# A change to a kernel

A Trainium2 kernel in Tile. Each change is traced through the code before it is run; then its result is given, and at the end why.

## The inputs

From the reference program:

~~~python
D_MODEL = 2048
BATCH = 1
SEQ = 256
DEPTH = 2
HEAD_DIM = 128
ROPE_THETA = 500000.0
ROPE_DIM = HEAD_DIM // 4
N_MEM = 256
X_HEADS = 4
MOBA_HEADS = 8
MOBA_BLOCK = 256
MOBA_TOPK = 3
MOBA_QCHUNK = 32
NSA_HEADS = 8
NSA_GROUPS = 2
NSA_CMP_LEN = 32
NSA_CMP_STRIDE = 16
NSA_SEL_LEN = 64
NSA_TOPK = 16
NSA_WINDOW = 512
NSA_QCHUNK = 64
WIN_QBLOCK = 128
RET_HEADS = 8
RET_DK = 256
RET_DV = 512
RET_CHUNK = 128
RET_THETA = 10000.0
D_FF = 5632
CONV_WIDTH = 3
N_EVEN = (DEPTH + 1) // 2
N_ODD = DEPTH // 2
RMS_EPS = 1e-6
NEG = -1e30
FORCE = 1e9
AB_SIZES = (MOBA_HEADS * HEAD_DIM,) * 3 + (NSA_HEADS * HEAD_DIM,) + (NSA_GROUPS * HEAD_DIM,) * 6 + (NSA_HEADS * 3,)
AB_COLS = sum(AB_SIZES)
C_SIZES = (RET_HEADS * RET_DK,) * 2 + (RET_HEADS * RET_DV,) * 2
C_COLS = sum(C_SIZES)
kernel_name = 'hybrid_moba_nsa_retention_convffn'
~~~

The reference program's inputs, by name, type and shape:

~~~text
x: float32 [1, 256, 2048]
mem: float32 [1, 256, 2048]
positions: int32 [1, 256]
norm_mix: float32 [2, 2048]
norm_cross: float32 [2, 2048]
norm_ffn: float32 [2, 2048]
norm_mem: float32 [2048]
norm_final: float32 [2048]
w_in_ab: float32 [1, 2048, 5656]
cmp_pe_k: float32 [1, 32, 128]
cmp_w1_k: float32 [1, 4096, 128]
cmp_w2_k: float32 [1, 128, 128]
cmp_pe_v: float32 [1, 32, 128]
cmp_w1_v: float32 [1, 4096, 128]
cmp_w2_v: float32 [1, 128, 128]
w_out_ab: float32 [1, 2048, 2048]
w_in_c: float32 [1, 2048, 12288]
ret_gn: float32 [1, 8, 512]
w_out_c: float32 [1, 4096, 2048]
w_q_x: float32 [2, 2048, 512]
w_kv_x: float32 [2, 2048, 1024]
w_o_x: float32 [2, 512, 2048]
w_up: float32 [2, 2048, 11264]
conv_w: float32 [2, 3, 11264]
conv_b: float32 [2, 11264]
w_down: float32 [2, 5632, 2048]
~~~

## The kernel

This version passes the check below.

~~~python
from contextlib import ExitStack
from collections import deque
from itertools import chain
import numpy as np
import concourse.bass as bass
import concourse.tile as tile
from concourse import mybir
from concourse._compat import with_exitstack
from concourse.masks import make_identity
F32 = mybir.dt.float32
F32R = mybir.dt.float32r
BF16 = mybir.dt.bfloat16
I32 = mybir.dt.int32
AF = mybir.ActivationFunctionType
ALU = mybir.AluOpType
AX = mybir.AxisListType
P = 128
S = 256
D = 2048
ND = D // P
EPS = 1e-6
NEG = -1e30
D_FF = 5632
NFF = D_FF // P
RET_HEADS = 8
FFN_CHUNKS = (6, 6, 8, 8, 8, 8)
MAGIC = 12582912.0
PAR, PAR_END = {}, 0
for _name, _n in (("mix", 32), ("cross", 32), ("mem", 16), ("ffn", 32), ("gn", 32), ("pe_k", 32),
                  ("pe_v", 32), ("conv0", 352), ("conv1", 352)):
    PAR[_name] = (PAR_END, PAR_END + _n)
    PAR_END += _n
def cols(c0, c1, n):
    return [(c, n) for c in range(c0, c1, n)]
WIDTHS = {
    "w_in_ab": cols(0, 2048, 256) + cols(2048, 3072, 512) + cols(3072, 5376, 256) + [(5376, 280)],
    "w_in_c": cols(0, 4096, 256) + cols(4096, 12288, 512),
    "w_up": cols(0, 2 * D_FF, 256),
    "w_q_x": cols(0, 512, 256),
    "w_kv_x": cols(0, 512, 256) + [(512, 512)],
    "w_out_ab": cols(0, D, 512),
    "w_out_c": cols(0, D, 512),
    "w_o_x": cols(0, D, 512),
    "w_down": cols(0, D, 512),
}
PI_IN = 3.1415925
def pieces(value, n, bits, top):
    out, rest, q = [], float(value), float(top)
    for _ in range(n):
        p = np.floor(rest / q) * q
        out.append(float(p))
        rest -= p
        q /= 2.0**bits
    out.append(float(np.float32(rest)))
    return out
@with_exitstack
def hybrid_kernel(ctx: ExitStack, tc: tile.TileContext, a, out):
    nc = tc.nc
    pe, act, dve, pool = nc.tensor, nc.scalar, nc.vector, nc.gpsimd
    sb = ctx.enter_context(tc.tile_pool(name="sb", bufs=1))
    ps = ctx.enter_context(tc.tile_pool(name="ps", bufs=1, space=bass.MemoryType.PSUM))
    count = [0]
    def new(shape, dt=F32, tag=None, bufs=1):
        count[0] += 1
        name = f"t{count[0]}"
        return sb.tile(shape, dt, name=name, tag=tag or name, bufs=bufs)
    def work(shape=(P, S), tag="w", bufs=12):
        return new(list(shape), F32, tag, bufs)
    def long():
        return new([P, 512], F32, "long", 9)
    def small(n):
        return new([P, n], F32, "small", 12)
    def acc_tile():
        count[0] += 1
        return ps.tile([P, 2, 512], F32, name=f"acc{count[0]}", tag="acc", bufs=2)
    def bank():
        count[0] += 1
        return ps.tile([P, 512], F32, name=f"bank{count[0]}", tag="bank", bufs=4)
    def slab_tile():
        return new([P, 2 * S], F32R, "xs", 32)
    ident = new([P, P])
    make_identity(nc, ident)
    ones = new([P, P])
    pool.memset(ones, 1.0)
    eps = new([P, 1])
    pool.memset(eps, EPS)
    ident_bf = new([P, P], BF16)
    stack = new([P, 32])
    def raw_tile():
        return new([P, 1024], F32, "raw", 4)
    par = new([P, PAR_END])
    def load_par(eng, *names):
        c0, c1 = PAR[names[0]][0], PAR[names[-1]][1]
        eng.dma_start(par[:, c0:c1], a["par"][:, c0:c1])
    def gain(name):
        return par[:, PAR[name][0] : PAR[name][1]]
    conv = [gain(f"conv{l}").rearrange("p (i j) -> p i j", i=4) for l in range(2)]
    def slabs4(name, i, dst, eng):
        eng.dma_start(dst, a[name][:, i * 4 * S : (i + 1) * 4 * S].rearrange("p (s t) -> p s t", t=S))
    class Norm:
        def __init__(self):
            self.sq = new([P, 8], F32, "sq", 2)
        def add(self, t, g):
            junk = new([P, 512], F32, "p", 7)
            act.activation(junk, part(t, g), AF.Square, accum_out=self.sq[:, 4 * t + g : 4 * t + g + 1])
        def column(self, c=None):
            v = small(2)
            dve.tensor_reduce(v, self.sq.rearrange("p (t i) -> p t i", t=2), axis=AX.X, op=ALU.add)
            self.c = rsqrt_of(v, D, c)
            return self.c
        def row_steps(self):
            self.r = new([P, S], F32, "rstd", 2)
            self.column()
            yield
            yield
            act.activation(self.r, on_rows(self.c), AF.Copy)
    def rsqrt_col(sums, n):
        b = bank()
        for t in range(2):
            pe.matmul(b[:, t : t + 1], sums[:, t * P : (t + 1) * P], ones[:, 0:1], start=True, stop=True)
        return rsqrt_of(b[:, 0:2], n)
    def rsqrt_of(sums, n, r=None):
        v = small(2)
        dve.tensor_scalar(v, sums, 1.0 / n, EPS, op0=ALU.mult, op1=ALU.add)
        i = new([P, 2], I32, "smalli", 4)
        dve.tensor_scalar(i, v.bitcast(I32), 1, None, op0=ALU.logical_shift_right)
        r = r.bitcast(I32) if r is not None else new([P, 2], I32, "rcol", 4)
        dve.tensor_scalar(r, i, -1.0, 1597463007.0, op0=ALU.mult, op1=ALU.add)
        r = r.bitcast(F32)
        dve.tensor_scalar_mul(v, v, -0.5)
        for _ in range(3):
            q = small(2)
            dve.tensor_mul(q, r, r)
            dve.tensor_mul(q, q, v)
            dve.scalar_tensor_tensor(r, q, 1.5, r, op0=ALU.add, op1=ALU.mult)
        return r
    def on_rows(col):
        b = bank()
        for t in range(2):
            pe.matmul(b[:, t * P : (t + 1) * P], col[:, t : t + 1].to_broadcast([P, P]), ident, start=True, stop=True)
        return b[:, 0:S]
    def xhat_hi(x, h, gcol):
        act.activation(x[:, 0:S], h, AF.Copy, scale=gcol)
    def xhat_lo(x, h, gcol):
        dve.scalar_tensor_tensor(x[:, S:], h, gcol, x[:, 0:S].bitcast(F32), op0=ALU.mult, op1=ALU.subtract)
    def xhat(h, gcol):
        x = slab_tile()
        xhat_hi(x, h, gcol)
        xhat_lo(x, h, gcol)
        return x
    def split(src):
        x = slab_tile()
        act.activation(x[:, 0:S], src, AF.Copy)
        dve.tensor_sub(x[:, S:], src, x[:, 0:S].bitcast(F32))
        return x
    class Weight:
        def __init__(self, name, k, layer=0):
            self.flat, self.k = a[name][layer], k
        def part(self, s, m, c0, ncol):
            o = self.k * c0 + s * P * ncol
            return self.flat[o : o + P * m * ncol].rearrange("(p f) -> p f", p=P)
    def weights(w, s0, ns, c0, ncol):
        per = 1024 // ncol
        for r0 in range(0, ns, per):
            m = min(per, ns - r0)
            raw, hi, lo = raw_tile(), new([P, 1024], F32R, "whi", 4), new([P, 1024], F32R, "wlo", 4)
            nc.sync.dma_start(raw[:, 0 : m * ncol], w.part(s0 + r0, m, c0, ncol))
            act.activation(hi[:, 0 : m * ncol], raw[:, 0 : m * ncol], AF.Copy)
            dve.tensor_sub(lo[:, 0 : m * ncol], raw[:, 0 : m * ncol], hi[:, 0 : m * ncol].bitcast(F32))
            for i in range(m):
                yield hi[:, i * ncol : (i + 1) * ncol], lo[:, i * ncol : (i + 1) * ncol]
    def product_b(w, xs, c0, evac, s0=0, n=2):
        run(product_b_steps(weights(w, s0, len(xs), c0, 2 * P), xs, evac), n=n)
    side = deque()
    def pump(n=2):
        for g in [side[i] for i in range(min(n, len(side)))]:
            if next(g, run) is run:
                side.remove(g)
    def run(*gens, n=2):
        gens = list(gens)
        while gens:
            for g in list(gens):
                if next(g, run) is run:
                    gens.remove(g)
                pump(n)
    def product_b_steps(ws, xs, evac, step=4, n=None, turn=True):
        acc = acc_tile()
        n = n or len(xs)
        for i, k0 in enumerate(range(0, n, step)):
            ks = range(k0, min(k0 + step, n))
            parts = [next(ws) for _ in ks]
            last = ks[-1] == n - 1
            kj = [(k, j) for k in ks for j in range(2)]
            jk = [(k, j) for j in range(2) for k in ks]
            def upper(order, end):
                for k, j in order:
                    pe.matmul(acc[:, j, :], parts[k - k0][0][:, j * P : (j + 1) * P], xs[k], start=(k == 0),
                              stop=(end and k == n - 1))
            def lower(order, end):
                for k, j in order:
                    pe.matmul(acc[:, j, 0:S], parts[k - k0][1][:, j * P : (j + 1) * P], xs[k][:, 0:S], start=False,
                              stop=(end and k == n - 1))
            if turn and i % 2:
                lower(kj, False)
                upper(jk if last else kj, last)
            else:
                upper(kj, False)
                lower(jk if last else kj, last)
            if not last:
                yield
        for j in range(2):
            evac(j, acc[:, j, :])
    def product_a(w, xs, c0, ncol, evac, n=2):
        run(product_a_steps(w, xs, c0, ncol, evac), n=n)
    def product_a_steps(w, xs, c0, ncol, evac, s0=0, ws=None, n=None):
        n = n or len(xs)
        ws = ws or weights(w, s0, n, c0, ncol)
        acc = acc_tile()
        for k in range(n):
            hi, lo = next(ws)
            for t in range(2):
                o = acc[:, t, 0:ncol]
                xh = xs[k][:, t * P : (t + 1) * P]
                xl = xs[k][:, S + t * P : S + (t + 1) * P]
                pe.matmul(o, xh, hi, start=(k == 0), stop=False)
                pe.matmul(o, xh, lo, start=False, stop=False)
                pe.matmul(o, xl, hi, start=False, stop=(k == n - 1))
            if k % 2 and k < n - 1:
                yield
        for t in range(2):
            evac(t, acc[:, t, 0:ncol])
    def halves(acc):
        t = work()
        act.activation(t, acc[:, S:], AF.Copy)
        u = work()
        dve.tensor_add(u, acc[:, 0:S], t)
        return u
    def into(dst, acc, row):
        dve.tensor_mul(dst, halves(acc), row)
    res = [new([P, D]) for _ in range(2)]
    def part(t, g):
        return res[t][:, 512 * g : 512 * g + 512]
    def feed(norm, xs, gains):
        def turn(g):
            yield
            yield
            for s in range(4 * g, 4 * g + 4):
                b = bank()
                for t in range(2):
                    pe.transpose(b[:, t * P : (t + 1) * P], res[t][:, s * P : (s + 1) * P], ident)
                xs[s] = xhat(b[:, 0:S], gains[:, s : s + 1])
        def f(g):
            for t in range(2):
                norm.add(t, g)
            side.append(turn(g))
        return f
    w_ab = Weight("w_in_ab", D)
    xs_mix = []
    x_in = [long().rearrange("p (s t) -> p s t", t=S) for _ in range(ND // 2)]
    held = [[], []]
    ready = [deque(), deque()]
    first = [product_b_steps(iter(ready[i].popleft, None), xs_mix, lambda j, acc, i=i: held[i].append(halves(acc)),
                             step=2, n=ND) for i in range(2)]
    cst, cmask, tri_f, posi = new([P, 4]), new([P, 2, 16]), work((P, P)), new([P, S], I32, "w", 12)
    def load_x(p):
        nc.sync.dma_start(x_in[p].rearrange("p s t -> p (s t)"), a["x"][:, 2 * p * S : (2 * p + 2) * S])
    def load_rows(t, g):
        nc.sync.dma_start(part(t, g), a["rows"][t * P : (t + 1) * P, 512 * g : 512 * g + 512])
    engines = {mybir.EngineType.Activation, mybir.EngineType.DVE, mybir.EngineType.PE}
    with tc.manual_schedule(engines=engines):
        act.activation(new([P, 1]), eps, AF.Copy, scale=eps)
        load_par(nc.sync, "mix")
        for p in range(ND // 2):
            i, c = p // 2, slice(p % 2 * 512, p % 2 * 512 + 512)
            if p % 2 == 0:
                raws = [raw_tile() for _ in range(2)]
                his = [new([P, 1024], F32R, "whi", 4) for _ in range(2)]
                los = [new([P, 1024], F32R, "wlo", 4) for _ in range(2)]
            if p < 4:
                load_x(p)
            for q in range(2):
                if p < 4 or p % 2 == 0:
                    d = c if p < 4 else slice(0, 1024)
                    nc.sync.dma_start(raws[q][:, d], w_ab.part(4 * i, 4, 4096 + 256 * q, 256)[:, d])
            if p == 3:
                for x in range(4, 8):
                    load_x(x)
            if p in (4, 6):
                for g in range(2):
                    load_rows(p // 2 - 2, g)
            for s in (2 * p, 2 * p + 1):
                xs_mix.append(slab_tile())
                xhat_hi(xs_mix[s], x_in[p][:, s % 2, :], gain("mix")[:, s : s + 1])
            if p == 0:
                dve.tensor_copy(his[0][:, c], raws[0][:, c])
            for s in (2 * p, 2 * p + 1):
                xhat_lo(xs_mix[s], x_in[p][:, s % 2, :], gain("mix")[:, s : s + 1])
            for q in range(2):
                if p or q:
                    act.activation(his[q][:, c], raws[q][:, c], AF.Copy)
                dve.tensor_sub(los[q][:, c], raws[q][:, c], his[q][:, c].bitcast(F32))
                ready[q].extend((his[q][:, k : k + 256], los[q][:, k : k + 256]) for k in range(c.start, c.stop, 256))
            for g in first:
                next(g, None)
            if p == 3:
                for t in (cst, cmask.rearrange("p t n -> p (t n)"), tri_f, posi.bitcast(F32), gain("cross"), gain("conv0")):
                    dve.memset(t[:, 0:1], 0.0)
    col = new([P, 2])
    row = new([P, S], F32, "rstd", 2)
    kcv = [long().rearrange("p (g n) -> p g n", g=2) for _ in range(2)]
    tri = new([P, P], BF16)
    def setup_steps():
        load_par(pool, "cross", "pe_v")
        pool.dma_start(tri_f, a["c_tri"])
        dve.tensor_copy(tri, tri_f)
        dve.tensor_copy(ident_bf, ident)
        dve.tensor_reduce(stack, ident.rearrange("p (q c) -> p c q", c=32), axis=AX.X, op=ALU.add)
        pool.dma_start(cmask, a["c_cmask"])
        yield
        load_par(pool, "conv0", "conv1")
    sin_l, cos_l = {}, {}
    def angle_steps(l, posi=None):
        posi = new([P, S], I32, "w", 12) if posi is None else posi
        pool.dma_start(posi, a["positions"][0].partition_broadcast(P))
        yield
        yield
        x, y, k = work(), work(), work()
        dve.tensor_copy(k, posi)
        dve.tensor_scalar_mul(x, k, cst[:, 1 - l : 2 - l])
        for period, parts in ((two_pi * 4096, pieces(two_pi * 4096, 6, 7, 256.0)),
                              (two_pi, pieces(two_pi, 4, 7, 2.0**-4))):
            dve.tensor_scalar(k, x, 1.0 / period, MAGIC, op0=ALU.mult, op1=ALU.add)
            dve.tensor_scalar(k, k, MAGIC, None, op0=ALU.subtract)
            for i, c in enumerate(parts):
                dve.scalar_tensor_tensor(x, k, -c, x, op0=ALU.mult, op1=ALU.add)
                if i % 3 == 2:
                    yield
        dve.tensor_scalar(y, x, np.pi / 2, -two_pi, op0=ALU.is_gt, op1=ALU.mult)
        dve.scalar_tensor_tensor(y, x, np.pi / 2, y, op0=ALU.add, op1=ALU.add)
        for src, dst in ((x, sin_l), (y, cos_l)):
            dve.tensor_scalar(src, src, PI_IN, -PI_IN, op0=ALU.min, op1=ALU.max)
            dst[l] = new([P, S]) if l else new([P, S], F32, "k", 12)
            act.activation(dst[l], src, AF.Sin)
    two_pi = 2.0 * np.pi
    pool.dma_start(cst, a["c_cols"])
    def softmax(s, spans, scale=1.0, gate=None):
        p = new([P, 512], F32, "p", 7)
        nm, sm, r = small(2), small(2), small(2)
        for t, (c0, c1) in enumerate(spans):
            dve.tensor_reduce(nm[:, t : t + 1], s[:, c0:c1], axis=AX.X, op=ALU.max, negate=True)
        if scale != 1.0:
            dve.tensor_scalar_mul(nm, nm, scale)
        for t, (c0, c1) in enumerate(spans):
            act.activation(p[:, c0:c1], s[:, c0:c1], AF.Exp, bias=nm[:, t : t + 1], scale=scale,
                           accum_out=sm[:, t : t + 1])
        dve.reciprocal(r, sm)
        if gate is not None:
            dve.tensor_mul(r, r, gate)
        for t, (c0, c1) in enumerate(spans):
            dve.tensor_scalar_mul(p[:, c0:c1], p[:, c0:c1], r[:, t : t + 1])
        return p
    def transposed(p, blocks, width):
        b = bank()
        for i, (t, kb) in enumerate(blocks):
            c = t * width + kb * P
            pe.transpose(b[:, i * P : (i + 1) * P], p[:, c : c + P], ident)
        n = len(blocks) * P
        pt = new([P, 512], F32, "p", 7)
        act.activation(pt[:, 0:n], b[:, 0:n], AF.Copy)
        return pt
    CAUSAL = ((0, P), (P, 3 * P))
    def causal(q, k, gate=None):
        s = bank()
        pe.matmul(s[:, 0:P], q[:, 0:P], k[:, 0:P], start=True, stop=False)
        pe.matmul(s[:, 0:P], ident_bf, tri, start=False, stop=True)
        pe.matmul(s[:, P : 3 * P], q[:, P:], k, start=True, stop=False)
        pe.matmul(s[:, 2 * P : 3 * P], ident_bf, tri, start=False, stop=True)
        return softmax(s, CAUSAL, 1.0, gate)
    def causal_t(p):
        return transposed(p, [(0, 0), (0, 1), (0, 2)], 0)
    def pv(o, v, pt, c0, first=True, last=True):
        pe.matmul(o[:, 0:S], v[0][:, c0 : c0 + P], pt[:, 0:S], start=first, stop=False)
        pe.matmul(o[:, P:S], v[1][:, c0 : c0 + P], pt[:, S : 3 * P], start=False, stop=last)
    mem_rms = []
    def mem_part(i):
        m = raw_tile()
        nc.sync.dma_start(m, a["mem"][:, 4 * i * S : (4 * i + 4) * S])
        return m
    def mem_rms_steps():
        total = new([P, S])
        for i in range(4):
            m = mem_part(i)
            act.activation(m, m, AF.Square)
            dve.tensor_add(m[:, 0:512], m[:, 0:512], m[:, 512:])
            if i == 0:
                dve.tensor_add(total, m[:, 0:S], m[:, S : 2 * S])
            else:
                dve.tensor_add(m[:, 0:S], m[:, 0:S], m[:, S : 2 * S])
                dve.tensor_add(total, total, m[:, 0:S])
            yield
            yield
        c = new([P, 2])
        b = bank()
        for t in range(2):
            pe.matmul(b[:, t : t + 1], total[:, t * P : (t + 1) * P], ones[:, 0:1], start=True, stop=True)
        rsqrt_of(b[:, 0:2], D, c)
        yield
        yield
        act.activation(total, on_rows(c), AF.Copy)
        mem_rms.extend((total, c))
    def cross(l, xs, norm, head_done):
        scale = P**-0.5
        qt, kt = [], []
        def ev_q(j, acc):
            q = new([P, S], F32, "k", 12)
            into(q, acc, norm.r)
            qt.append(q)
        xm = []
        w_q, w_kv, w_o = Weight("w_q_x", D, l), Weight("w_kv_x", D, l), Weight("w_o_x", 512, l)
        def mem_steps():
            for i in range(4):
                m = mem_part(i)
                for s in range(4):
                    xm.append(xhat(m[:, s * S : (s + 1) * S], gain("mem")[:, 4 * i + s : 4 * i + s + 1]))
                yield
        side.extend((norm.row_steps(), mem_steps()))
        run(*[product_b_steps(weights(w_q, 0, ND, 2 * P * blk, 2 * P), xs, ev_q) for blk in range(2)], n=4)
        def ev_k(j, acc):
            k = new([P, S], F32, "k", 12)
            into(k, acc, mem_rms[0])
            kt.append(k)
        os, vs = [None] * 4, []
        def head(h):
            yield
            s = bank()
            for t in range(2):
                pe.matmul(s[:, t * S : (t + 1) * S], qt[h][:, t * P : (t + 1) * P], kt[h], start=True, stop=True)
            p = softmax(s, ((0, S), (S, 2 * S)), scale)
            yield
            yield
            yield
            pt = transposed(p, [(t, kb) for kb in range(2) for t in range(2)], S)
            while not vs:
                yield
            o = bank()
            for kb in range(2):
                pe.matmul(o[:, 0:S], vs[kb][:, h * P : (h + 1) * P], pt[:, kb * S : (kb + 1) * S], start=(kb == 0), stop=(kb == 1))
            os[h] = split(o[:, 0:S])
        for blk in range(2):
            product_b(w_kv, xm, blk * 2 * P, ev_k, n=4)
            side.extend(head(2 * blk + i) for i in range(2))
        v = [long(), long()]
        product_a(w_kv, xm, 512, 512, lambda t, acc: act.activation(v[t], acc, AF.Copy, scale=mem_rms[1][:, t : t + 1]),
                  n=4)
        vs.extend(v)
        while side:
            pump(4)
        out_product(w_o, os, 0, head_done)
    def residual(g, done=None):
        def ev(t, acc):
            dve.tensor_add(part(t, g), part(t, g), acc)
            if t and done is not None:
                done(g)
        return ev
    def out_product(w, xs, s0, done=None):
        for g in range(4):
            run(product_a_steps(w, xs, 512 * g, 512, residual(g, done), s0=s0))
    def mixer_ab(xs, row, col, kcv):
        w = w_ab
        scale = P**-0.5
        cos_k, cos_q, row_q = new([P, S], F32, "tabs", 3), new([P, S], F32, "tabs", 3), new([P, S], F32, "tabs", 3)
        sin_k = new([32, S])
        def start_steps():
            norm = Norm()
            for g in range(4):
                if g > 1:
                    for t in range(2):
                        load_rows(t, g)
            for g in range(4):
                for t in range(2):
                    norm.add(t, g)
                yield
            norm.column(col)
            yield
            act.activation(row, on_rows(col), AF.Copy)
            for i in range(2):
                for j in range(2):
                    dve.tensor_mul(kcv[i][:, j, :], held[i][j], row)
            yield from angle_steps(0, posi)
            dve.tensor_copy(cos_k, row)
            dve.tensor_mul(cos_k[0:32, :], row[0:32, :], cos_l[0][0:32, :])
            dve.tensor_scalar_mul(cos_q, cos_k, scale)
            dve.tensor_scalar_mul(row_q, row, scale)
            dve.scalar_tensor_tensor(sin_k, sin_l[0][0:32, :], cst[0:32, 2:3], row[0:32, :], op0=ALU.mult, op1=ALU.mult)
        swap = [(i + 16) % 32 for i in range(32)]
        def rotated(dst, u, isq):
            m = work()
            dve.stream_shuffle(m[0:32, :], u[0:32, :], swap)
            dve.tensor_mul(dst, u, cos_q if isq else cos_k)
            dve.scalar_tensor_tensor(m[0:32, :], m[0:32, :], scale if isq else 1.0, sin_k, op0=ALU.mult, op1=ALU.mult)
            dve.tensor_add(dst[0:32, :], dst[0:32, :], m[0:32, :])
        def block(c0, ev):
            product_b(w, xs, c0, ev)
        def compress(i, kind, t, done):
            rs = []
            for f in range(8):
                r = new([P, 512], F32, "xs", 32)
                nc.sync.dma_start(r, a["cmp_w1_" + kind][:, 512 * f : 512 * f + 512])
                rs.append(r.rearrange("p (l j) -> p l j", j=P))
                yield
            v = t.rearrange("p g (n l) -> p l g n", l=16)
            es = []
            for f in range(2):
                pe_t = gain("pe_" + kind)[:, 16 * f : 16 * f + 16]
                e = long().rearrange("p (l c) -> p l c", c=32)
                pool.memset(e[:, :, 30:32], 0.0)
                for g in range(2):
                    dve.tensor_add(e[:, :, 15 * g : 15 * g + 15], v[:, :, g, f : f + 15],
                                   pe_t.unsqueeze(2).to_broadcast([P, 16, 15]))
                es.append(e)
            hq = bank()
            w2 = new([P, P], F32, "cmp_w2", 1)
            nc.sync.dma_start(w2, a["cmp_w2_" + kind][0])
            for li in range(8):
                if li % 2 == 0:
                    yield
                for q in range(4):
                    ll = 8 * q + li
                    pe.matmul(hq[32 * q : 32 * q + 32, 0:P], es[ll // 16][:, ll % 16], rs[ll // 4][:, ll % 4, :],
                              start=(li == 0), stop=(li == 7))
            hs4 = work((P, P))
            act.activation(hs4, hq[:, 0:P], AF.Copy)
            yield
            yield
            hp = bank()
            pe.matmul(hp[:, 0:32], hs4, stack, start=True, stop=True)
            yield
            ex = small(32)
            act.activation(ex[:, 0:30], hp[:, 0:30], AF.Exp, scale=-1.0)
            dve.tensor_scalar_add(ex[:, 0:30], ex[:, 0:30], 1.0)
            dve.reciprocal(ex[:, 0:30], ex[:, 0:30])
            if kind == "k":
                hs = small(32)
                dve.tensor_mul(hs[:, 0:30], hp[:, 0:30], ex[:, 0:30])
                yield
                yield
                b = bank()
                pe.matmul(b[:, 0:30], w2, hs[:, 0:30], start=True, stop=True)
                kc = new([P, 2, 15])
                dve.tensor_copy(kc.rearrange("p g n -> p (g n)"), b[:, 0:30])
                done.append(kc)
            else:
                hss = []
                for g in range(2):
                    hs = new([P, 4, 32], F32, "cmp_hs", 2)
                    pool.memset(hs, 0.0)
                    for r in range(4):
                        dve.tensor_mul(hs[:, r, 0:15], hp[:, 15 * g : 15 * g + 15], ex[:, 15 * g : 15 * g + 15])
                    hss.append(hs)
                yield
                yield
                vcs = []
                for g in range(2):
                    b = bank()
                    pe.matmul(b[:, 0:P], hss[g].rearrange("p r n -> p (r n)"), w2, start=True, stop=True)
                    vc = new([P, P])
                    dve.tensor_copy(vc, b[:, 0:P])
                    vcs.append(vc)
                done.append(vcs)
        vs = long().rearrange("p (t c) -> p t c", t=2)
        vw = long().rearrange("p (t c) -> p t c", t=2)
        ks = [long().rearrange("p (g n) -> p g n", g=2) for _ in range(2)]
        gate = new([P, 2, 24])
        def ev_w(t, acc):
            act.activation(vw[:, t, :], acc[:, 0:256], AF.Copy, scale=col[:, t : t + 1])
            dve.tensor_scalar(gate[:, t, :], acc[:, 256:280], col[:, t : t + 1], -1.0, op0=ALU.mult, op1=ALU.mult)
        comp = []
        side.extend((start_steps(), setup_steps()))
        side.append(compress(0, "k", kcv[0], comp))
        product_a(w, xs, 4864, 256, lambda t, acc: act.activation(vs[:, t, :], acc, AF.Copy, scale=col[:, t : t + 1]))
        product_a(w, xs, 5376, 280, ev_w)
        act.activation(gate, gate, AF.Exp)
        dve.tensor_scalar_add(gate, gate, 1.0)
        dve.reciprocal(gate, gate)
        side.append(compress(1, "v", kcv[1], comp))
        block(4608, lambda j, acc: rotated(ks[0][:, j, :], halves(acc), False))
        block(5120, lambda j, acc: rotated(ks[1][:, j, :], halves(acc), False))
        gate_v = gate.rearrange("p t (h c) -> p t h c", c=3)
        def nsa_queries(g, blk, qr, qu):
            def ev(j, acc):
                u = halves(acc)
                q0 = new([P, S], F32, "k", 12)
                dve.tensor_mul(q0, u, row_q)
                q1 = new([P, S], F32, "k", 12)
                rotated(q1, u, True)
                qu.append(q0)
                qr.append(q1)
            block(3072 + (2 * g + blk) * 2 * P, ev)
        def nsa_group(g, qr, qu):
            yield
            yield
            while not comp:
                yield
            sc = bank()
            scv = sc[:, 0:128].rearrange("p (t r n) -> p t r n", t=2, r=4)
            for t in range(2):
                for r in range(4):
                    pe.matmul(scv[:, t, r, 0:15], qu[r][:, t * P : (t + 1) * P], comp[0][:, g, :], start=True, stop=True)
            e = work((P, 2, 4, 16))
            pcp = work((P, 2, 4, 32))
            pool.memset(pcp, 0.0)
            for t in range(2):
                dve.tensor_add(e[:, t, :, 0:15], scv[:, t, :, 0:15],
                               cmask[:, t, 0:15].unsqueeze(1).to_broadcast([P, 4, 15]))
            mx = small(8)
            mxv = mx.rearrange("p (t r) -> p t r", t=2)
            dve.tensor_reduce(mxv, e[:, :, :, 0:15], axis=AX.X, op=ALU.max)
            dve.tensor_scalar_max(mx, mx, -1e29)
            for t in range(2):
                dve.tensor_sub(e[:, t, :, 0:15], e[:, t, :, 0:15],
                               mxv[:, t, :].unsqueeze(2).to_broadcast([P, 4, 15]))
            act.activation(e[:, :, :, 0:15], e[:, :, :, 0:15], AF.Exp)
            sm = small(8)
            smv = sm.rearrange("p (t r) -> p t r", t=2)
            dve.tensor_reduce(smv, e[:, :, :, 0:15], axis=AX.X, op=ALU.add)
            dve.tensor_scalar_max(sm, sm, 1e-30)
            dve.reciprocal(sm, sm)
            dve.tensor_mul(smv, smv, gate_v[:, :, 4 * g : 4 * g + 4, 0])
            for t in range(2):
                dve.tensor_mul(pcp[:, t, :, 0:15], e[:, t, :, 0:15],
                               smv[:, t, :].unsqueeze(2).to_broadcast([P, 4, 15]))
            side.extend(nsa_head(g, r, qr[r]) for r in range(4))
            yield
            yield
            yield
            b = bank()
            for t in range(2):
                pe.transpose(b[:, t * P : (t + 1) * P], pcp[:, t].rearrange("p r n -> p (r n)"), ident)
            pct = work()
            dve.tensor_copy(pct, b[:, 0:S])
            pcts[g] = pct
        def nsa_head(g, r, q):
            h = 4 * g + r
            p_s = causal(q, ks[0][:, g, :], gate_v[:, :, h, 1])
            p_w = causal(q, ks[1][:, g, :], gate_v[:, :, h, 2])
            yield
            yield
            t_s = causal_t(p_s)
            yield
            t_w = causal_t(p_w)
            yield
            while len(comp) < 2:
                yield
            vc = comp[1]
            o = bank()
            pe.matmul(o[:, 0:S], vc[g][32 * r : 32 * r + 32, :], pcts[g][32 * r : 32 * r + 32, :], start=True, stop=False)
            pv(o, (vs[:, 0], vs[:, 1]), t_s, g * P, first=False, last=False)
            pv(o, (vw[:, 0], vw[:, 1]), t_w, g * P, first=False)
            os[8 + h] = split(o[:, 0:S])
        def moba_head(i, q, k, v):
            yield
            yield
            p = causal(q, k)
            yield
            yield
            t = causal_t(p)
            yield
            o = bank()
            pv(o, v, t, (i % 4) * P)
            os[i] = split(o[:, 0:S])
        os, pcts = [None] * 16, {}
        for g in range(2):
            qr, qu = [], []
            for blk in range(2):
                nsa_queries(g, blk, qr, qu)
            side.append(nsa_group(g, qr, qu))
        for quad in range(2):
            v = [long(), long()]
            product_a(w, xs, 2048 + quad * 512, 512,
                      lambda t, acc: act.activation(v[t], acc, AF.Copy, scale=col[:, t : t + 1]))
            for pair in range(2):
                i0 = 4 * quad + 2 * pair
                qs, kk = [], []
                def evq(j, acc):
                    q = new([P, S], F32, "k", 12)
                    rotated(q, halves(acc), True)
                    qs.append(q)
                def evk(j, acc):
                    k = new([P, S], F32, "k", 12)
                    rotated(k, halves(acc), False)
                    kk.append(k)
                block(i0 * P, evq)
                block(1024 + i0 * P, evk)
                side.extend(moba_head(i0 + j, qs[j], kk[j], v) for j in range(2))
        order = list(range(8, 16)) + list(range(0, 8))
        return order, os
    def ffn(l, xs, norm, done):
        side.append(norm.row_steps())
        cp = conv[l]
        w_up, w_down = Weight("w_up", D, l), Weight("w_down", D_FF, l)
        def convolved(acc, j):
            t = work()
            act.activation(t, acc[:, S:], AF.Copy)
            u = long()[:, 0 : S + 2]
            pool.memset(u[:, 0:2], 0.0)
            dve.tensor_add(t, acc[:, 0:S], t)
            dve.tensor_mul(u[:, 2:], t, norm.r)
            c = work()
            act.activation(c, u[:, 2:], AF.Identity, bias=cp[:, 3, j : j + 1], scale=cp[:, 2, j : j + 1])
            dve.scalar_tensor_tensor(c, u[:, 1 : S + 1], cp[:, 1, j : j + 1], c, op0=ALU.mult, op1=ALU.add)
            dve.scalar_tensor_tensor(c, u[:, 0:S], cp[:, 0, j : j + 1], c, op0=ALU.mult, op1=ALU.add)
            return c
        def up(s0, n):
            os = []
            for pair in range(n // 2):
                j0 = s0 + 2 * pair
                gs = []
                def ev_gate(j, acc):
                    c = convolved(acc, j0 + j)
                    sg = new([P, S], F32, "k", 12)
                    act.activation(sg, c, AF.Silu)
                    gs.append(sg)
                def ev_val(j, acc):
                    c = convolved(acc, NFF + j0 + j)
                    dve.tensor_mul(c, c, gs[j])
                    os.append(split(c))
                product_b(w_up, xs, j0 * P, ev_gate, n=4)
                product_b(w_up, xs, (NFF + j0) * P, ev_val)
            return os
        s0, prev = 0, None
        for n in FFN_CHUNKS:
            os = up(s0, n)
            if prev is not None:
                out_product(w_down, prev[1], prev[0])
            prev = (s0, os)
            s0 += n
        out_product(w_down, prev[1], prev[0], done)
    def mixer_c(xs, norm, done):
        w = Weight("w_in_c", D)
        w_out = Weight("w_out_c", 2 * D)
        cos_r, sin_r = new([P, S], F32, "tabs", 3), new([P, S], F32, "tabs", 3)
        def start_steps():
            yield from norm.row_steps()
            dve.tensor_mul(cos_r, cos_l[1], norm.r)
            dve.tensor_mul(sin_r, sin_l[1], norm.r)
        side.append(start_steps())
        def rot_block(c0):
            us = []
            product_b(w, xs, c0, lambda j, acc: us.append(halves(acc)))
            r = long().rearrange("p (d n) -> p d n", d=2)
            m = work()
            dve.tensor_mul(r[:, 0, :], us[0], cos_r)
            dve.tensor_mul(m, us[1], sin_r)
            dve.tensor_sub(r[:, 0, :], r[:, 0, :], m)
            m = work()
            dve.tensor_mul(r[:, 1, :], us[0], sin_r)
            dve.tensor_mul(m, us[1], cos_r)
            dve.tensor_add(r[:, 1, :], r[:, 1, :], m)
            return r
        def head(h, os):
            dec = new([P, S], F32, "k", 12)
            pool.dma_start(dec, a["c_decay"][h])
            q = rot_block(h * 2 * P)
            k = rot_block(D + h * 2 * P)
            v = [long(), long()]
            def ev_v(t, acc):
                sm = small(1)
                act.activation(v[t], acc, AF.Identity, scale=norm.c[:, t : t + 1], accum_out=sm)
                dve.tensor_scalar_mul(sm, sm, -1.0 / 512)
                dve.tensor_scalar_add(v[t], v[t], sm)
            product_a(w, xs, 2 * D + h * 512, 512, ev_v)
            y = [long(), long()]
            ready = []
            def attend():
                sp = bank()
                for d in range(2):
                    pe.matmul(sp[:, 0:S], k[:, d, 0:P], q[:, d, :], start=(d == 0), stop=(d == 1))
                for d in range(2):
                    pe.matmul(sp[:, S : S + P], k[:, d, P:], q[:, d, P:], start=(d == 0), stop=(d == 1))
                pr = new([P, 512], F32, "p", 7)
                dve.tensor_mul(pr[:, 0:S], sp[:, 0:S], dec)
                dve.tensor_mul(pr[:, S : S + P], sp[:, S : S + P], dec[:, 0:P])
                yield
                yield
                ssq = small(2)
                for t in range(2):
                    b = bank()
                    pe.matmul(b, pr[:, t * P : (t + 1) * P], v[0], start=True, stop=(t == 0))
                    if t:
                        pe.matmul(b, pr[:, S : S + P], v[1], start=False, stop=True)
                    act.activation(y[t], b, AF.Copy)
                    act.activation(new([P, 512], F32, "p", 7), y[t], AF.Square, accum_out=ssq[:, t : t + 1])
                ready.append(rsqrt_of(ssq, 512))
            side.append(attend())
            sg = [new([P, 512], F32, "p", 7) for _ in range(2)]
            product_a(w, xs, 2 * D + 4096 + h * 512, 512,
                      lambda t, acc: act.activation(sg[t], acc, AF.Silu, scale=norm.c[:, t : t + 1]))
            def gated():
                while not ready:
                    yield
                for t in range(2):
                    dve.scalar_tensor_tensor(y[t], y[t], ready[0][:, t : t + 1], sg[t], op0=ALU.mult, op1=ALU.mult)
                yield
                yield
                for s in range(4):
                    b = bank()
                    for t in range(2):
                        pe.transpose(b[:, t * P : (t + 1) * P], y[t][:, s * P : (s + 1) * P], ident)
                    os[4 * (h % 2) + s] = xhat(b[:, 0:S], gain("gn")[:, 4 * h + s : 4 * h + s + 1])
                    if s == 1:
                        yield
            side.append(gated())
        prev = None
        for hp in range(RET_HEADS // 2):
            os = [None] * 8
            head(2 * hp, os)
            head(2 * hp + 1, os)
            if prev is not None:
                out_product(w_out, prev[1], prev[0])
            prev = (8 * hp, os)
        out_product(w_out, prev[1], prev[0], done)
    class Ordered:
        def __init__(self, order, os):
            self.order, self.os = order, os
        def __getitem__(self, k):
            return self.os[self.order[k]]
    def stage(gains):
        norm, xs = Norm(), [None] * ND
        return norm, xs, feed(norm, xs, gains)
    def mix_out(g, os, done):
        w = Weight("w_out_ab", D)
        ws = chain(weights(w, 8, 8, g * 512, 512), weights(w, 0, 8, g * 512, 512))
        return product_a_steps(None, os, 0, 512, residual(g, done), ws=ws, n=ND)
    def layers():
        os = Ordered(*mixer_ab(xs_mix, row, col, kcv))
        norm, xs, done = stage(gain("cross"))
        run(mix_out(0, os, done), mix_out(1, os, done))
        assert not any(x is None for x in os.os)
        side.extend((angle_steps(1), mem_rms_steps()))
        for g in range(2, 4):
            run(mix_out(g, os, done), n=4)
        n_ffn, xs_f, done = stage(gain("ffn"))
        cross(0, xs, norm, done)
        n_mix, xs_m, done = stage(gain("mix")[:, ND:])
        ffn(0, xs_f, n_ffn, done)
        norm, xs, done = stage(gain("cross")[:, ND:])
        mixer_c(xs_m, n_mix, done)
        n_ffn, xs_f, done = stage(gain("ffn")[:, ND:])
        cross(1, xs, norm, done)
        norm = Norm()
        gains = [long() for _ in range(4)]
        for g in range(4):
            pool.dma_start(gains[g], a["norm_final"][g * 512 : (g + 1) * 512].partition_broadcast(P))
        ys = {}
        def final(g):
            for t in range(2):
                norm.add(t, g)
                ys[t, g] = new([P, 512], F32, "xs", 32)
                dve.tensor_mul(ys[t, g], part(t, g), gains[g])
        ffn(1, xs_f, n_ffn, final)
        c = norm.column()
        for g in range(4):
            for t in range(2):
                y = ys[t, g]
                if t == 0:
                    dve.tensor_scalar_mul(y, y, c[:, t : t + 1])
                else:
                    act.activation(y, y, AF.Copy, scale=c[:, t : t + 1])
                (nc.sync if t == 0 else act).dma_start(out[0, t * P : (t + 1) * P, g * 512 : (g + 1) * 512], y)
    with tc.manual_schedule(engines={mybir.EngineType.PE}):
        layers()
def constants():
    q, k = np.arange(P)[:, None], np.arange(P)[None, :]
    tri = np.where(k <= q, 0.0, NEG).astype(np.float32)
    tok = np.arange(2)[None, :, None] * P + np.arange(P)[:, None, None]
    cmask = np.where(np.arange(16)[None, None, :] * 16 + 31 <= tok, 0.0, NEG).astype(np.float32)
    def inv(theta, half):
        e = -np.arange(half, dtype=np.float32) / np.float32(half)
        return np.power(np.float64(np.float32(theta)), e.astype(np.float64)).astype(np.float32)
    cols = np.zeros((P, 4), np.float32)
    cols[:, 0] = inv(10000.0, 128)
    cols[:, 1] = inv(500000.0, 16)[np.arange(P) % 16]
    cols[:, 2] = np.where(np.arange(P) % 32 < 16, -1.0, 1.0)
    g = 1.0 - 2.0 ** (-5.0 - np.arange(RET_HEADS))
    n, m = np.arange(2 * P)[None, None, :], np.arange(P)[None, :, None]
    decay = np.where(n >= m, g[:, None, None] ** np.maximum(n - m, 0), 0.0) / 16.0
    return {"c_tri": tri, "c_cmask": cmask, "c_cols": cols, "c_decay": decay.astype(np.float32)}
def columns(v):
    return np.ascontiguousarray(v.reshape(-1, P).T)
def features(v):
    return np.ascontiguousarray(v[0].T.reshape(ND, P, S).transpose(1, 0, 2).reshape(P, ND * S))
def laid_out(name, w):
    groups = FFN_CHUNKS if name == "w_down" else (w.shape[1] // P,)
    out = []
    for c0, n in WIDTHS[name]:
        s0 = 0
        for g in groups:
            for r0 in range(0, g, 1024 // n):
                m = min(1024 // n, g - r0)
                r = (s0 + r0) * P
                part = w[:, r : r + m * P, c0 : c0 + n].reshape(-1, m, P, n).transpose(0, 2, 1, 3)
                out.append(part.reshape(-1, m * P * n))
            s0 += g
    return np.concatenate(out, axis=1)
def arranged(inputs):
    data = {k: np.ascontiguousarray(inputs[k]) for k in ("positions", "cmp_w2_k", "cmp_w2_v")}
    for k in ("cmp_w1_k", "cmp_w1_v"):
        data[k] = np.ascontiguousarray(inputs[k].reshape(-1, P, P).transpose(1, 0, 2).reshape(P, -1))
    data["x"], data["mem"] = features(inputs["x"]), features(inputs["mem"])
    data["rows"], data["norm_final"] = np.ascontiguousarray(inputs["x"][0]), np.ascontiguousarray(inputs["norm_final"])
    par = {"mix": inputs["norm_mix"], "cross": inputs["norm_cross"], "mem": inputs["norm_mem"], "ffn": inputs["norm_ffn"],
           "gn": inputs["ret_gn"], "pe_k": inputs["cmp_pe_k"], "pe_v": inputs["cmp_pe_v"]}
    for l in range(2):
        par[f"conv{l}"] = np.concatenate([inputs["conv_w"][l], inputs["conv_b"][l][None]])
    data["par"] = np.concatenate([columns(par[k]) for k in PAR], axis=1)
    for name in WIDTHS:
        data[name] = laid_out(name, inputs[name])
    return data
def kernel(**inputs):
    import concourse.bacc as _bacc
    from concourse.bass_utils import run_bass_kernel_spmd as _run
    nc = _bacc.Bacc("TRN2", target_bir_lowering=False, num_devices=1)
    arrays, args = {}, {}
    data = arranged({k: np.asarray(v) for k, v in inputs.items()})
    data.update(constants())
    for name, v in data.items():
        arrays[f"in_{name}_dram"] = v
        args[name] = nc.dram_tensor(f"in_{name}_dram", v.shape, mybir.dt.from_np(v.dtype), kind="ExternalInput").ap()
    out = nc.dram_tensor("out_0_dram", (1, S, D), F32, kind="ExternalOutput").ap()
    with tile.TileContext(nc) as tc:
        hybrid_kernel(tc, args, out)
    r = _run(nc, [arrays], core_ids=[0])
    return r.results[0]["out_0_dram"]
~~~

## The check

Each version is built for the chip and then run in the instruction-level simulator with its race detector on. The run must end, and the outputs must be finite and agree with the reference within bounds. A version can fail by a data race, a semaphore race, a deadlock, NaN or inf, wrong values, a read of memory that it has not written, or a refusal by the build. The simulator fills memory that was never written with NaN and refuses most reads of bytes that still belong to an earlier tile. Tile gives a tile its slot at its first write; tiles of one tag take their slots in the order in which the code first writes them, while other ready work may be reordered; a deadlock over slots is found when the kernel is built.

## Change 1, to the kernel above

~~~diff
--- before.py
+++ after.py
@@ -71,8 +71,8 @@
     def small(n):
         return new([P, n], F32, "small", 12)
     def acc_tile():
-        count[0] += 1
-        return ps.tile([P, 2, 512], F32, name=f"acc{count[0]}", tag="acc", bufs=2)
+        count[0] += 2
+        return [ps.tile([P, 512], F32, name=f"acc{count[0] + i}", tag="acc", bufs=4) for i in range(2)]
     def bank():
         count[0] += 1
         return ps.tile([P, 512], F32, name=f"bank{count[0]}", tag="bank", bufs=4)
@@ -194,11 +194,11 @@
             jk = [(k, j) for j in range(2) for k in ks]
             def upper(order, end):
                 for k, j in order:
-                    pe.matmul(acc[:, j, :], parts[k - k0][0][:, j * P : (j + 1) * P], xs[k], start=(k == 0),
+                    pe.matmul(acc[j], parts[k - k0][0][:, j * P : (j + 1) * P], xs[k], start=(k == 0),
                               stop=(end and k == n - 1))
             def lower(order, end):
                 for k, j in order:
-                    pe.matmul(acc[:, j, 0:S], parts[k - k0][1][:, j * P : (j + 1) * P], xs[k][:, 0:S], start=False,
+                    pe.matmul(acc[j][:, 0:S], parts[k - k0][1][:, j * P : (j + 1) * P], xs[k][:, 0:S], start=False,
                               stop=(end and k == n - 1))
             if turn and i % 2:
                 lower(kj, False)
@@ -209,7 +209,7 @@
             if not last:
                 yield
         for j in range(2):
-            evac(j, acc[:, j, :])
+            evac(j, acc[j])
     def product_a(w, xs, c0, ncol, evac, n=2):
         run(product_a_steps(w, xs, c0, ncol, evac), n=n)
     def product_a_steps(w, xs, c0, ncol, evac, s0=0, ws=None, n=None):
@@ -219,7 +219,7 @@
         for k in range(n):
             hi, lo = next(ws)
             for t in range(2):
-                o = acc[:, t, 0:ncol]
+                o = acc[t][:, 0:ncol]
                 xh = xs[k][:, t * P : (t + 1) * P]
                 xl = xs[k][:, S + t * P : S + (t + 1) * P]
                 pe.matmul(o, xh, hi, start=(k == 0), stop=False)
@@ -228,7 +228,7 @@
             if k % 2 and k < n - 1:
                 yield
         for t in range(2):
-            evac(t, acc[:, t, 0:ncol])
+            evac(t, acc[t][:, 0:ncol])
     def halves(acc):
         t = work()
         act.activation(t, acc[:, S:], AF.Copy)
@@ -285,9 +285,6 @@
             if p == 3:
                 for x in range(4, 8):
                     load_x(x)
-            if p in (4, 6):
-                for g in range(2):
-                    load_rows(p // 2 - 2, g)
             for s in (2 * p, 2 * p + 1):
                 xs_mix.append(slab_tile())
                 xhat_hi(xs_mix[s], x_in[p][:, s % 2, :], gain("mix")[:, s : s + 1])
@@ -472,14 +469,14 @@
         sin_k = new([32, S])
         def start_steps():
             norm = Norm()
-            for g in range(4):
-                if g > 1:
-                    for t in range(2):
-                        load_rows(t, g)
-            for g in range(4):
-                for t in range(2):
-                    norm.add(t, g)
-                yield
+            tg = [(t, g) for g in range(4) for t in range(2)]
+            for i in range(10):
+                if i < 8:
+                    load_rows(*tg[i])
+                if i > 1:
+                    norm.add(*tg[i - 2])
+                if i < 9:
+                    yield
             norm.column(col)
             yield
             act.activation(row, on_rows(col), AF.Copy)
@@ -502,6 +499,8 @@
         def block(c0, ev):
             product_b(w, xs, c0, ev)
         def compress(i, kind, t, done):
+            for _ in range(8):
+                yield
             rs = []
             for f in range(8):
                 r = new([P, 512], F32, "xs", 32)
~~~

### Trace

1. The diff, hunk by hunk.
 - `acc_tile`: one `[P, 2, 512]` PSUM tile with `bufs=2` becomes a list of two `[P, 512]` tiles, tag `acc`, `bufs=4`; `count` advances by 2.
 - `product_b_steps`: the matmul outputs become `acc[j]` and `acc[j][:, 0:S]`, and the evacuation gets `acc[j]`.
 - `product_a_steps`: the output becomes `acc[t][:, 0:ncol]`, in the matmuls and in the evacuation.
 - Preamble: the `load_rows` calls at p = 4 and 6 (groups 0 and 1 of both `res` tiles) go.
 - `start_steps`: eight loads and eight `norm.add` calls run in a ten-trip loop, add two trips behind load, nine yields in it.
 - `compress`: eight bare yields at the start.

2. PSUM space and names. Before, `acc` held 2 tiles × 2 banks; now 4 × 1. `bank` holds 4. The total is 8 banks of 2 KiB, which the Trainium skill gives per partition. For names, suppose `count` is 10: it becomes 12 and the tiles are `acc12`, `acc13`. The next call makes `count` at least 14, so `acc14`, `acc15`. No name repeats inside the prefix.

3. Slot order of `acc`. Could the pair be first written in an order that differs from the list? In `product_b_steps` the trip i = 0 runs `upper(kj, False)`, whose first entries are (0, 0), (0, 1): `acc[0]`, then `acc[1]`. In `product_a_steps`, k = 0 runs t = 0, then 1. The preamble holds the two `first` generators open, four tiles; `run(mix_out(0, ...), mix_out(1, ...))` and the two query products in `cross` hold four as well. No caller opens three products. A new product's first tile takes a slot that an earlier evacuation frees, and that evacuation depends only on earlier PE work, so no cycle over slots appears.

4. Accumulation flags. Each bank gets `start=(k == 0)` once on 512 or `ncol` columns, then `start=False` matmuls. By the PSUM page of the Trainium skill a first matmul clears bits over its whole bank and quadrants. `acc[0]` and `acc[1]` lie in different banks, so neither clears the other. The `lower` writes at columns 0:256 fall on columns `upper` has set at the same k. The consumers `halves`, `convolved`, `residual` and the activation lambdas slice or take a 2-D operand; `pe.matmul(b, ...)` elsewhere already takes a whole 2-D tile. These shapes agree.

5. Rows of `res`. Loop by hand: i = 0 loads (0,0); i = 1 loads (1,0); i = 2 loads (0,1) and adds (0,0); i = 7 loads (1,3) and adds (1,2); i = 8 adds (0,3); i = 9 adds (1,3). Every `norm.add(t, g)` follows its load by two trips, so its `part(t, g)` is written first. The eight adds write all eight columns of `sq` before `norm.column(col)`. The residual adds come much later, after all the products of `mixer_ab`.

6. How many pumps does `start_steps` now need? Trips 0 to 8 each end in a yield, so `next` calls 1 to 9 end there. Call 10 runs trip 9, falls through to `norm.column(col)`, and yields. Call 11 computes `row`, `kcv` and enters `angle_steps`. Formerly the loop had four yields: `col` was written in call 5 and `kcv` in call 6. Both have moved five calls later.

7. Does `compress` still follow `kcv`? `side` starts as `start_steps`, `setup_steps`, `compress`. `pump(2)` takes the first two. Pump 1 runs setup to its yield; pump 2 finishes and removes it; `compress` first advances at pump 3. Eight bare yields and eight load yields put its read of `kcv` in its call 17, pump 19. `kcv` is written at pump 11. The added delay covers this reader.

8. Does anything else read `col` sooner? The first product after the `side.append` is
 `product_a(w, xs, 4864, 256, lambda t, acc: act.activation(vs[:, t, :], acc, AF.Copy, scale=col[:, t : t + 1]))`.
 Its generator has n = 16 and yields at `if k % 2 and k < n - 1`: k = 1, 3, 5, 7, 9, 11, 13, seven yields. `run` alternates one `next` of the product with one `pump(2)`, and there is one generator. So seven pumps happen before the product's eighth `next`, which runs k = 14 and 15 and then both `evac` calls.

9. State at that evacuation. `start_steps` has had seven calls: it stopped after trip i = 6, having loaded (0,3) and added (0,2). `norm.column(col)` needs call 10. Formerly seven calls exceeded the required five, so `col` was ready; now seven falls short of ten.

10. Could `col` have been written elsewhere, or pumped earlier? `col = new([P, 2])` sits after the preamble with its own tag. The preamble memset list names `cst`, `cmask`, `tri_f`, `posi` and two `par` ranges, not `col`. Its only writer is `rsqrt_of` through `column(col)`. The preamble advances `first` by `next(g, None)` directly, with `side` empty, and `mixer_ab` does nothing with `run` before this product. So the two evacuating activations are emitted before any write of `col`. Tile takes dependencies from the order in which the code issues accesses: this read has no earlier write to wait for, and the later write would at most be ordered after it.

11. Later readers. `ev_w` evacuates after 15 pumps, beyond call 10, so it would see `col`. `block(4608, ...)` uses `cos_k`, after further pumps; that does not alter what the earlier read meets.

12. Forecast. The PSUM split appears sound, and the delay in `compress` protects `kcv` only. The slower `start_steps` leaves `col` unwritten when the first `product_a` uses it as a scale, on every schedule, since the order is fixed by Python. The expected first failure is a read of memory never written, ahead of any NaN it would carry on into `vs`.

Verdict before the run: it reads memory that it has not written, or goes out of bounds (chance of passing: 4 in 100).

### Result

The version read memory that it had not written, or went out of bounds.

~~~text
RuntimeError: Attempt to read data for sbuf tensor t74_371 (id: 75) accessed memory that's uninitialized
~~~

## Trying a fix

Step 10 found this fault: `t74_371` is `col`, the 74th count (73 are used before it). Steps 8 and 9 give seven pumps against call 10. This repair brings `norm.column(col)` to call 7 or earlier, keeping the loads there, two trips ahead.

~~~diff
--- before.py
+++ after.py
@@ -470,11 +470,11 @@
         def start_steps():
             norm = Norm()
-            tg = [(t, g) for g in range(4) for t in range(2)]
-            for i in range(10):
-                if i < 8:
-                    load_rows(*tg[i])
-                if i > 1:
-                    norm.add(*tg[i - 2])
-                if i < 9:
+            for i in range(6):
+                for t in range(2):
+                    if i < 4:
+                        load_rows(t, i)
+                    if i > 1:
+                        norm.add(t, i - 2)
+                if i < 5:
                     yield
             norm.column(col)
~~~

Five yields put `column(col)` in call 6 and `kcv` in call 7; the first evacuation follows seven pumps. The rotary tables finish in call 12, before their reader after 19 pumps. `compress` reads `kcv` at pump 19, and the NSA heads still fill `os[8:]` before `mix_out`. No tile is added. The remaining risk is a race from the PSUM split or the delayed `compress`, which the first fault may have hidden. Chance of passing: 86 in 100.

The patched version passed the check.

The run confirms that `col` is written before the first evacuation reads it; the patched version was not run on a chip. This cures the fault by moving the write to call 6, one call inside the seven pumps. The add still trails its load by two trips. What goes is the pace of one row tile per trip: each of the first four trips now loads two row tiles, and each of the last four adds two. The single run tests the PSUM split and the `compress` delay only together with this patch.

## Why change 1 failed

The deciding rule is that Tile orders accesses as the code issues them: a read emitted before any write of its tile has nothing to wait for, and the later write can only follow it. The Python code fixes that order of emission, and the message, which names `col`, bears the fault out. In the passing kernel, five calls against seven pumps protected this line. A chip would be harmed too, since by the code it would scale `vs` by whatever bytes `col` held (not run).

The trace in hindsight. Steps 8 to 10 decided it, and the recount agrees. Step 4 is false in one detail: the `lower` writes "fall on columns `upper` has set at the same k". With `turn` true, odd trips run `lower(kj, False)` first, so with `step=4`, at k = 4 to 7, `lower` precedes `upper`; those columns were set by `upper` at k = 0. Step 3's evacuation that "depends only on earlier PE work" is too narrow as well: `ev_q`, for one, also reads `norm.r`, which an `act.activation` writes. Nothing in the verdict hung on either. Step 7's pumps 19 against 11 hold. The patched version keeps the PSUM split, the row loads inside `start_steps` and the eight yields in `compress`, and it passed, which settles those doubts for the check. No second fault showed.

To carry over. When yields are added to a side generator that the main products pump, recount the calls up to each tile's first write against the pumps before every reader. A delay added to one reader, here `compress`, does not cover the others.
